# A change to a kernel

A Trainium2 kernel in Tile. Each change is traced through the code before it is run; then its result is given, and at the end why.

## The inputs

From the reference program:

~~~python
D_MODEL = 1024
BATCH = 1
SEQ = 512
DEPTH = 2
DEC_BATCH = 8
DEC_SEQ = 4
PAST_LEN = 2048
PAGE_SIZE = 128
HEAD_DIM = 64
SB_HEADS = 4
SB_WIDTH = SB_HEADS * HEAD_DIM
FOX_HEADS = 4
FOX_WIDTH = FOX_HEADS * HEAD_DIM
SSM_HEADS = 8
SSM_HEAD_DIM = 64
SSM_INNER = SSM_HEADS * SSM_HEAD_DIM
SSM_GROUPS = 2
SSM_STATE = 128
SSM_CONV = 4
SSM_CONV_DIM = SSM_INNER + 2 * SSM_GROUPS * SSM_STATE
SSM_CHUNK = 128
Q_BLOCK = 128
N_BRANCH = 3
FFN_HIDDEN = 4 * D_MODEL
RMS_EPS = 1e-6
NEG_INF = -1e30
DT_MIN = 0.001
DT_MAX = 0.1
SPLIT_SIZES = (SB_WIDTH, SB_WIDTH, SB_WIDTH, FOX_WIDTH, FOX_WIDTH, FOX_WIDTH, FOX_HEADS,
               SSM_INNER, SSM_CONV_DIM, SSM_HEADS, N_BRANCH * D_MODEL)
IN_WIDTH = sum(SPLIT_SIZES)
kernel_name = 'hybrid_stickbreak_ssd_fox_step'
~~~

The reference program's inputs, by name, type and shape:

~~~text
x_prompt: float32 [1, 512, 1024]
x_sample: float32 [8, 4, 1024]
cache_sb_k: float32 [2, 160, 128, 4, 64]
cache_sb_v: float32 [2, 160, 128, 4, 64]
cache_fox_k: float32 [2, 160, 128, 4, 64]
cache_fox_v: float32 [2, 160, 128, 4, 64]
cache_fox_logf: float32 [2, 160, 128, 4]
state_ssm: float32 [2, 8, 8, 64, 128]
state_conv: float32 [2, 8, 3, 1024]
page_table: int32 [8, 16]
norm1_g: float32 [2, 1024]
w_in: float32 [2, 1024, 6156]
b_forget: float32 [2, 4]
conv_w: float32 [2, 4, 1024]
conv_b: float32 [2, 1024]
dt_bias: float32 [2, 8]
a_log: float32 [2, 8]
d_skip: float32 [2, 8]
ssm_norm_g: float32 [2, 512]
w_sb_out: float32 [2, 256, 1024]
w_ssm_out: float32 [2, 512, 1024]
w_fox_out: float32 [2, 256, 1024]
w_o: float32 [2, 1024, 1024]
norm2_g: float32 [2, 1024]
w_up: float32 [2, 1024, 4096]
w_down: float32 [2, 4096, 1024]
final_norm_g: float32 [1024]
~~~

## The kernel

This version passes the check below. Parts that the changes do not touch are left out, as marked.

~~~python
from contextlib import ExitStack
import numpy as np
import concourse.bass as bass
import concourse.tile as tile
from concourse import mybir
F32 = mybir.dt.float32
F32R = mybir.dt.float32r
I32 = mybir.dt.int32
AF = mybir.ActivationFunctionType
OP = mybir.AluOpType
AX = mybir.AxisListType
PSUM = bass.MemoryType.PSUM
DRAM = bass.MemoryType.DRAM
P = 128
D = 1024
KD = D // P
DEPTH = 2
NP = 512
NB = 8
NQ = 4
NS = NB * NQ
T = NP + NS
TH = T // 2
PAST = 2048
PAGE = 128
NPG = PAST // PAGE
HD = 64
HALF = 4 * T
NEG = -1e30
EPS = 1e-6
COL_SB = 0
COL_FX = 768
COL_F = 1536
COL_Z = 1540
COL_XBC = 2052
COL_DT = 3076
COL_GATE = 3084
SLAB_SB, SLAB_FX, SLAB_SMALL, SLAB_Z, SLAB_XBC, SLAB_GATE = 0, 6, 12, 13, 17, 25
LR = NP + 3 + 7 * NB
LA = LR - 3
FFN = 4096
def _constants():
    cols, parts, at = {}, [], 0
    def add(name, a):
        nonlocal at
        b = np.zeros((P, a.shape[1]), np.float32)
        b[:a.shape[0]] = a
        cols[name] = (at, at + a.shape[1])
        parts.append(b)
        at += a.shape[1]
# ... lines 51 to 54 left out
    same = b[:, None] == b[None, :]
# ... lines 56 to 68 left out
    reset = np.ones((64, T))
    reset[:, NP::NQ] = 0.0
    reset[32:, 0:NP:P] = 0.0
    sm = (tb[:, None] == tb[None, :]) & (t[:, None] <= t[None, :])
    four = lambda m: np.tile(m, (4, 1))
    add("smneg", four(np.where(sm, 0.0, NEG)))
    add("last", four((tb[:, None] * NQ + NQ - 1) == t[None, :]))
    add("bmask", four(tb[:, None] == np.arange(NB)[None, :]))
    add("ymask", (r % 32 // NQ)[:, None] == 2 * np.arange(4)[None, :] + (r // 64)[:, None])
# ... lines 78 to 83 left out
    add("rep", np.tile(np.eye(P).reshape(P, 4, 1, 32), (1, 1, 4, 1)).reshape(P, 512))
# ... lines 85 to 87 left out
def _slabs(w, kb, n):
    depth, rows, columns = w.shape
    w = w.reshape(depth, rows // (kb * P), kb, P, columns // n, n)
    return np.ascontiguousarray(w.transpose(0, 1, 4, 3, 2, 5).reshape(depth, -1, P, kb * n))
PCOL, _at = {}, 0
# ... lines 93 to 96 left out
NPC = _at
def _params(inputs):
    g = {n: np.asarray(inputs[n]) for n in ("norm1_g", "norm2_g", "conv_w", "conv_b", "ssm_norm_g", "final_norm_g")}
    pc = np.concatenate([g[n].reshape(-1, P) for n in g]).T
    skip = np.asarray(inputs["d_skip"]).reshape(DEPTH, 4, 2)[:, :, np.arange(P) // 64].transpose(2, 0, 1)
    fb = np.zeros((P, DEPTH, 2), np.float32)
    fb[0:4, :, 0] = np.asarray(inputs["b_forget"]).T
    fb[32:40, :, 0] = np.asarray(inputs["dt_bias"]).T
    fb[32:40, :, 1] = np.asarray(inputs["a_log"]).T
    return np.ascontiguousarray(np.concatenate([pc, skip.reshape(P, -1), fb.reshape(P, -1)], 1))
def _layout(inputs):
# ... lines 108 to 111 left out
    for name, kb, n in (("w_o", KD, P), ("w_up", KD, P), ("w_down", 4, 2 * P), ("w_ssm_out", 4, 2 * P),
                        ("w_sb_out", 2, 4 * P), ("w_fox_out", 2, 4 * P)):
        out[name] = _slabs(np.asarray(inputs[name]), kb, n)
    x = np.concatenate([np.asarray(inputs["x_prompt"]).reshape(NP, D), np.asarray(inputs["x_sample"]).reshape(NS, D)])
    out["x"] = np.ascontiguousarray(x.reshape(2, TH, 2, 4, P).transpose(0, 2, 4, 3, 1))
    h0 = np.asarray(inputs["state_ssm"])
# ... lines 118 to 131 left out
def _restore(o):
    r = {n: o[n] for n in o if n[:2] in ("p_", "s_")}
    y = o["y"].transpose(0, 4, 1, 3, 2).reshape(T, D)
    r["y_prompt"], r["y_sample"] = y[:NP].reshape(1, NP, D), y[NP:].reshape(NB, NQ, D)
    for n in ("sb_k", "fox_k"):
        k = o[n].transpose(0, 3, 2, 1).reshape(DEPTH, T, 4, HD)
        r["p_" + n], r["s_" + n] = k[:, None, :NP], k[:, NP:].reshape(DEPTH, NB, NQ, 4, HD)
    r["p_ssm"] = o["p_state"].transpose(0, 2, 1).reshape(DEPTH, 1, 8, HD, P)
    r["s_ssm"] = o["s_state"].transpose(0, 1, 3, 4, 2).reshape(DEPTH, NB, 8, HD, P)
    c = o["conv"].transpose(0, 3, 2, 1).reshape(DEPTH, 27, D)
    r["p_conv"], r["s_conv"] = c[:, None, :3], c[:, 3:].reshape(DEPTH, NB, 3, D)
    return tuple(np.ascontiguousarray(r[n]) for n in _RETURNED)
def _trunk(ctx, tc, i, o, cc):
    nc = tc.nc
    act, dve, pool = nc.scalar, nc.vector, nc.gpsimd
    NPOOL = i["cache_sb_v"].shape[1]
    cst = ctx.enter_context(tc.tile_pool(name="cst", bufs=1))
    wp = ctx.enter_context(tc.tile_pool(name="wp", bufs=2))
    hp = ctx.enter_context(tc.tile_pool(name="hp", bufs=11))
    kvp = ctx.enter_context(tc.tile_pool(name="kvp", bufs=8))
    tr = ctx.enter_context(tc.tile_pool(name="tr", bufs=4))
    sm = ctx.enter_context(tc.tile_pool(name="sm", bufs=2))
    ps = ctx.enter_context(tc.tile_pool(name="ps", bufs=1, space=PSUM))
    dr = ctx.enter_context(tc.tile_pool(name="dr", bufs=2, space=DRAM))
    def half(dtype=F32):
        return hp.tile([P, HALF], dtype, tag="half", name="half")
    def blocks(t, n=4):
        return t[:, :n * T].rearrange("p (k t) -> p k t", t=T)
    class Feat:
        def __init__(self, n=KD, dtype=F32, now=True):
            self.n = n
            self.tiles = [blocks(half(dtype)) for _ in range(n // 4 if now else 0)]
        def at(self, k, t0, t1):
            return self.tiles[k // 4][:, k % 4, t0:t1]
    class Tokens:
        def __init__(self):
            self.tiles = [half()[:, :4 * T].rearrange("p (s k t) -> p s k t", s=2, t=TH) for _ in range(2)]
        def at(self, k, t0, t1):
            return self.tiles[k // 4][:, t0 // TH, k % 4]
    class View:
        def __init__(self, ap):
            self.ap, self.n = ap, ap.shape[1]
        def at(self, k, t0, t1):
            return self.ap[:, k, t0:t1]
    def kv(dtype=F32):
        return kvp.tile([P, 1024], dtype, tag="kv", name="kv")
    def trt():
        return tr.tile([P, 512], F32, tag="tr", name="tr", bufs=3)
    def tst():
        return tr.tile([P, 512], F32, tag="ts", name="ts", bufs=4)
    def gt():
        return tr.tile([P, TH], F32, tag="gt", name="gt", bufs=4)
    def rawt():
        return tr.tile([P, LR], F32, tag="raw", name="raw", bufs=5)
    BANKS = {"g": 2, "z": 2, "t": 1, "o": 1, "s": 1, "a": 1}
    def bank(tag):
        return ps.tile([P, 512], F32, tag=tag, name=tag, bufs=BANKS[tag])
    pe = {"t": 0.0}
    def mm(out, w, x, **kw):
        n = float(np.prod(x.shape[1:]))
        pe["t"] += n * (1 if x.dtype == F32R else 4) * out.shape[0] / P / 2400
        nc.tensor.matmul(out, w, x, **kw)
    def turned(out, x, one):
        pe["t"] += 0.1
        nc.tensor.transpose(out, x, one)
    def weave(*streams):
        live = [dict(g=g, n=n, a=a, b=b, done=0, at=0.0, cond=None) for g, n, a, b in streams]
# ... lines 199 to 212 left out
    def after(res, key):
        yield lambda: key in res
    def run(g):
        for _ in g:
            pass
    def some(g, n):
        for _ in range(n):
            yield next(g)
    def chain(*gs):
        for g in gs:
            yield from g
    act.preload_act_table_set("natural_log_exp_and_others")
    C = cst.tile([P, cc["reset"][0]], F32, name="C")
    x = Tokens()
    nc.sync.dma_start(x.tiles[0][:, 0], i["x"][0, 0])
    nc.scalar.dma_start(x.tiles[1][:, 0], i["x"][0, 1])
    nc.scalar.dma_start(C[:, P:2 * P], i["consts"][:, P:2 * P])
    PC = cst.tile([P, NPC + 6 * DEPTH], F32, name="PC")
    nc.scalar.dma_start(PC, i["params"])
    nc.gpsimd.dma_start(C[:, :P], i["consts"][:, :P])
    def cv(name, rows=P):
        a, b = cc[name]
        return C[:rows, a:b]
    ident, ones = cv("ident"), cv("ones")
    epsb = cst.tile([P, 1], F32, name="epsb")
    dve.memset(epsb, EPS)
    DSK = PC[:, NPC:NPC + 4 * DEPTH].rearrange("p (l k) -> p l k", l=DEPTH)
    FB = PC[:64, NPC + 4 * DEPTH:].rearrange("p (l n) -> p l n", l=DEPTH)
    sgnb = cst.tile([64, DEPTH], F32, name="sgnb")
    mulc = cst.tile([64, DEPTH], F32, name="mulc")
    idx = [cst.tile([P, 65], I32, name=f"idx{l}") for l in range(DEPTH)]
    def pc(name, l, k):
        c = PCOL[name, l] + k
        return PC[:, c:c + 1]
    def parameters():
        nc.sync.dma_start(C[:, 2 * P:], i["consts"][:, 2 * P:cc["reset"][0]])
        ptl = tr.tile([P, 65], I32, tag="ts", name="ptl", bufs=4)
        setup = trt()
# ... lines 251 to 265 left out
    lrows = i["cache_fox_logf"].rearrange("l n s h -> (l n) (s h)")
    def gather(dst, rows, index):
        nc.gpsimd.indirect_dma_start(dst, None, rows, bass.IndirectOffsetOnAxis(ap=index, axis=0))
    def halves():
        return ((0, 0, TH), (1, TH, T))
    def split(hi, lo, src):
        act.copy(hi, src)
        dve.tensor_tensor(lo, src, hi.bitcast(F32), op=OP.subtract)
    def wsplit(raw, kb, n, keep=False):
        if keep:
            hi, lo = [kv(F32R).rearrange("p (k c) -> p k c", k=kb) for _ in range(2)]
        else:
            hi = wp.tile([P, kb, n], F32R, tag="wh", name="wh")
            lo = wp.tile([P, kb, n], F32R, tag="wl", name="wl")
        act.copy(hi, raw)
        dve.tensor_tensor(lo, raw, hi.bitcast(F32), op=OP.subtract)
        return hi, lo
    def wslab(src, kb, n, keep=False):
        raw = wp.tile([P, kb, n], F32, tag="wr", name="wr", bufs=2)
        nc.sync.dma_start(raw, src.rearrange("p (k c) -> p k c", k=kb))
        return wsplit(raw, kb, n, keep)
    turn = {"n": 0, "tags": ("g",)}
# ... lines 288 to 300 left out
    def soft(u, src):
        act.activation(u, src, AF.Abs)
        act.activation(u, u, AF.Exp, scale=-1.0)
        act.activation(u, u, AF.Ln, bias=1.0)
    def sigmoid(out, src):
        soft(out, src)
        dve.scalar_tensor_tensor(out, src, 0.0, out, op0=OP.min, op1=OP.subtract)
        act.activation(out, out, AF.Exp)
    def softplus(out, src):
        soft(out, src)
        dve.scalar_tensor_tensor(out, src, 0.0, out, op0=OP.max, op1=OP.add)
    def rsqrt(acc, scale):
        rb = gt()
        act.activation(rb, acc, AF.Ln, scale=scale, bias=epsb)
        act.activation(rb, rb, AF.Exp, scale=-0.5)
        return rb
    def rstd(ssq, scale, n, tag="g"):
        acc = bank(tag)[:, :n]
        mm(acc, ones, ssq)
        return rsqrt(acc, scale)
    def sumsq(ssq, x, k, s):
        src = x.at(k, s * TH, (s + 1) * TH)
        if k == 0:
            act.activation(ssq, src, AF.Square)
        else:
            q = tst()[:, :TH]
            act.activation(q, src, AF.Square)
            dve.tensor_tensor(ssq, ssq, q, op=OP.add)
    def scaled(h, x, gname, l, rb, s):
        t0, t1 = s * TH, (s + 1) * TH
        for k in range(KD):
            u = gt()
            dve.scalar_tensor_tensor(u, x.at(k, t0, t1), pc(gname, l, k), rb, op0=OP.mult, op1=OP.mult)
            split(h[0].at(k, t0, t1), h[1].at(k, t0, t1), u)
    def norm(h, x, gname, l, ssqs, s):
        scaled(h, x, gname, l, rstd(ssqs[s], 1.0 / D, TH, "t"), s)
    def ssq_tiles():
        t = sm.tile([P, T], F32, tag="ssq", name="ssq", bufs=1)
        return t[:, :TH], t[:, TH:], t
    h = Feat(dtype=F32R), Feat(dtype=F32R)
    idle = tr.tile([P, 512], F32R, tag="tr", name="idle", bufs=3)
# ... lines 342 to 345 left out
    for s in range(2):
        acc = bank("t")[:, :TH]
        for k in range(KD):
            q = tst()[:, :TH]
            square = act.activation(q, x.at(k, s * TH, (s + 1) * TH), AF.Square)
            if s == 0:
                squared = square.ins
            if s == 0 and k == 3:
                with tc.issue_after(square.ins):
                    for u in range(2):
# ... lines 356 to 358 left out
    def qkv(res, l, col, h, ko, vo, vT, head):
        t = half()
        q = t[:, :2 * NP].rearrange("p (c t) -> p c t", t=NP)
        kT = t[:, 2 * NP:2 * NP + 2 * T].rearrange("p (c t) -> p c t", t=T)
        vn = tr.tile([P, 5, 256], F32, tag="vn", name="vn", bufs=2)
        qs = sm.tile([P, 2, NS], F32, tag="qs", name="qs")
        res.update(q=q, kT=kT, vn=vn, qs=qs)
        ws = []
        for m, s in [(m, s) for s in range(2) for m in range(head)] + [(m, s) for m in range(head, 6) for s in range(2)]:
# ... lines 368 to 370 left out
            for t0, t1 in ((s * TH, (s + 1) * TH),):
                a = unit(ws[m], 0, h, s)
                if m < 2:
                    act.mul(q[:, c, t0:min(t1, NP)], a[:, :min(t1, NP) - t0], 0.125)
                    if s:
                        act.mul(qs[:, c, :], a[:, NP - t0:], 0.125)
                elif m < 4:
                    act.copy(kT[:, c, t0:t1], a)
                else:
                    act.copy(vT[:, c, t0:t1], a)
                yield
        nc.sync.dma_start(o[ko][l], kT)
        for js in ((0, 1), (2, 3), (4,)):
            n = P if js[0] < 4 else NS
# ... lines 385 to 389 left out
            if js[0] < 4:
                yield
        nc.sync.dma_start(o["p_" + vo][l, 0].rearrange("(j p) h d -> p j (h d)", p=P), vn[:, :4, :])
        nc.sync.dma_start(o["s_" + vo][l].rearrange("b q h d -> (b q) (h d)"), vn[:NS, 4, :])
        res["whole"] = True
    def diag(ap, q0, fill, strict):
        pool.affine_select(ap, ap, pattern=[[-1, P]], compare_op=OP.is_gt if strict else OP.is_ge,
                           fill=fill, base=0, channel_multiplier=1)
    def sb_weights(w, z, n):
        softplus(w[:, :n], z[:, :n])
        diag(w[:, n - P:n], n - P, 0.0, True)
        dve.tensor_tensor_scan(w[:, n - 1::-1] if n == 512 else w[:, :n][:, ::-1],
                               w[:, :n][:, ::-1], w[:, :n][:, ::-1], 0.0, op0=OP.add, op1=OP.bypass)
        dve.tensor_tensor(w[:, :n], z[:, :n], w[:, :n], op=OP.subtract)
        diag(w[:, n - P:n], n - P, NEG, True)
        act.activation(w[:, :n], w[:, :n], AF.Exp)
    def fx_weights(w, z, n, cq, ck):
        dve.scalar_tensor_tensor(w[:, :n], z[:, :n], cq, ck[:, :n], op0=OP.add, op1=OP.subtract)
        diag(w[:, n - P:n], n - P, NEG, False)
        softmax(w[:, :n])
    def softmax(w):
        st = sm.tile([P, 2], F32, tag="st", name="st", bufs=4)
        dve.tensor_reduce(st[:, 0:1], w, axis=AX.X, op=OP.max, negate=True)
        act.activation(w, w, AF.Exp, bias=st[:, 0:1], accum_out=st[:, 1:2])
        dve.reciprocal(st[:, 1:2], st[:, 1:2])
        dve.tensor_scalar(w, w, st[:, 1:2], None, op0=OP.mult)
    def prompt_attention(r, y, weights):
        for c in range(2):
            wt = tr.tile([P, 2, 13 * P], F32, tag="pt", name="pt", bufs=1)
# ... lines 419 to 436 left out
            for k in range(4):
                for e in (1, 0):
                    mm(acc[64 * e:64 * e + 64, k * P:], r["vn"][:, k, (2 * c + e) * 64:(2 * c + e) * 64 + 64],
                       wt[:, e, 4 * k * P:(3 * k + 4) * P], start=k == 0, stop=k == 3)
            act.copy(y[:, c, :NP], acc)
        r["prompt"] = True
    def sample_queries(qs):
        Q = sm.tile([P, 640], F32, tag="Q", name="Q", bufs=1)
        Qs = Q[:, :512].rearrange("p (c u r) -> p c u r", c=4, u=4)
        Qn = Q[:, 512:].rearrange("p (c r) -> p c r", c=4)
        pool.memset(Q, 0.0)
        rep = trt()
        nc.sync.dma_start(rep, i["consts"][:, cc["rep"][0]:cc["rep"][1]])
        b = bank("s")
        for c in range(2):
            for u in range(4):
                mm(b[:, (c * 4 + u) * NS:(c * 4 + u + 1) * NS],
                   rep[:, u * P:(u + 1) * P], qs[:, c, :])
        msk = cv("qsel").unsqueeze(1).unsqueeze(2).to_broadcast([P, 2, 4, 4])
        for c in range(2):
            for u in range(4):
                e = u // 2
                dve.tensor_tensor(
                    Qs[:, c::2, u, e * 16:e * 16 + 16].rearrange("p g (q a) -> p g q a", q=4),
                    b[:, (c * 4 + u) * NS:(c * 4 + u + 1) * NS].rearrange("p (g a q) -> p g q a", g=2, q=4),
                    msk, op=OP.mult)
            for e in range(2):
                r = slice(64 * e, 64 * e + 64)
                act.copy(Qn[r, c::2, e * 16:e * 16 + 16].rearrange("p g (q a) -> p g q a", q=4),
                         qs[r, c, :].rearrange("p (g a q) -> p g q a", g=2, q=4))
        return Qs, Qn
    class Cached:
        def __init__(self, jobs, depth):
            self.jobs, self.tiles, self.depth = list(jobs), [], depth
        def ahead(self, n=None):
            while self.jobs and len(self.tiles) < (self.depth if n is None else n):
                t = kv()
                gather(t, *self.jobs.pop(0))
                self.tiles.append(t)
        def take(self, n):
            self.ahead(n)
            got, self.tiles = self.tiles[:n], self.tiles[n:]
            return got
    def key_jobs(l, kc, c):
        return [(krows[kc], idx[l][:, n:n + 1]) for n in range(8 * c, 8 * c + 8)]
    def value_jobs(l, vc, c):
        return [(vrows[vc], idx[l][:, n:n + 1]) for n in range(32 + NB * c, 32 + NB * (c + 1))]
    def chunk_scores(rows, Qs):
        zb = bank("s")
        for pg in range(4):
            kts = [t.rearrange("p (u j) -> p u j", u=8) for t in rows.take(2)]
            for u in range(4):
                for r in reversed(range(4)):
                    mm(zb[32 * r:32 * r + 32, pg * P:(pg + 1) * P], Qs[:, r, u, :],
                       kts[r // 2][:, (r % 2) * 4 + u, :], start=u == 0, stop=u == 3)
            rows.ahead()
            yield
        return zb
    def regrouped(col):
        b = bank("s")
        mm(b[:, :1], cv("regroup"), col)
        out = sm.tile([P, 1], F32, tag="regroup", name="regroup")
        dve.tensor_copy(out, b[:, :1])
        return out
    def chunk_values(rows, w, acc, first, last):
        wv = w.rearrange("p (n t) -> p t n", t=4)
        b = bank("s")
        for t in range(4):
            turned(b[:, t * P:(t + 1) * P], wv[:, t, :], ident)
        wt = tst()
        act.copy(wt, b)
        yield 1.5
        for g in range(2):
            vs = rows.take(4)
            rows.ahead()
            for t in range(4):
                for a in reversed(range(4)):
                    mm(acc[32 * a:32 * a + 32, g * 256:(g + 1) * 256], wt[:, t * P + a:(t + 1) * P:4],
                       vs[a][:, t * 256:(t + 1) * 256], start=first and t == 0, stop=t == 3 and (first or last and g == 1))
            yield
    def new_scores(Qn, kT):
        zn = bank("s")
        for r in range(4):
            mm(zn[32 * r:32 * r + 32, :NS], Qn[:, r, :], kT[:, r % 2, NP:])
        return zn[:, :NS]
    def new_values(w, vn, stop):
        b = bank("s")
        turned(b[:NS, :P], w, ident)
        wn = gt()[:NS, :P]
        act.copy(wn, b[:NS, :P])
        acc = bank("a")
        for a in range(4):
            mm(acc[32 * a:32 * a + 32, :], wn[:, a::4],
               vn[:NS, 4, :].unsqueeze(1).to_broadcast([NS, 2, 256]), start=True, stop=stop)
        return acc
    def sample_output(os_, y):
        b = bank("s")
        for u in range(4):
            turned(b[:, u * P:(u + 1) * P], os_[:, u * P:(u + 1) * P], ident)
        bv = b.rearrange("p (g c a k h q) -> p g c k h a q", g=2, c=2, a=4, k=2, h=4)
        ys = y[:, :, NP:].rearrange("p c (g n) -> p c g n", g=2)
        for c in range(2):
            for e in range(2):
                hr = slice(64 * e, 64 * e + 64)
                for g in range(2):
                    act.copy(ys[hr, c, g, :].rearrange("p (a q) -> p a q", q=4), bv[hr, g, c, g, 2 * c + e])
    def sb_sample(l, r, y):
        k, v = "cache_sb_k", "cache_sb_v"
        jobs = key_jobs(l, k, 3)
        for c in (2, 1, 0):
            jobs += key_jobs(l, k, c) + value_jobs(l, v, c + 1)
        rows = Cached(jobs + value_jobs(l, v, 0), 6)
        rows.ahead()
        Qs, Qn = sample_queries(r["qs"])
        zn = sm.tile([P, NS], F32, tag="zn", name="zn", bufs=1)
        act.copy(zn, new_scores(Qn, r["kT"]))
        sn = sm.tile([P, NS], F32, tag="sn", name="sn", bufs=1)
        softplus(sn, zn)
        dve.tensor_tensor(sn, sn, cv("sb01"), op=OP.mult)
        dve.tensor_tensor_scan(sn[:, ::-1], sn[:, ::-1], sn[:, ::-1], 0.0, op0=OP.add, op1=OP.bypass)
        dve.tensor_tensor(zn, zn, sn, op=OP.subtract)
        dve.tensor_tensor(zn, zn, cv("sbneg"), op=OP.add)
        act.activation(zn, zn, AF.Exp)
        later = sm.tile([P, 1], F32, tag="later", name="later")
        dve.tensor_copy(later, sn[:, 0:1])
        w = acc = None
        for c in (3, 2, 1, 0):
            zb = yield from chunk_scores(rows, Qs)
            z, sc = tst(), tst()
            act.copy(z, zb)
            softplus(sc, z)
            dve.tensor_tensor_scan(sc[:, ::-1], sc[:, ::-1], sc[:, ::-1], later, op0=OP.add, op1=OP.bypass)
            later = sm.tile([P, 1], F32, tag="later", name="later")
            dve.tensor_copy(later, sc[:, 0:1])
            dve.tensor_tensor(z, z, sc, op=OP.subtract)
            act.activation(z, z, AF.Exp)
            yield
            if c == 3:
                yield lambda: "whole" in r
                acc = new_values(zn, r["vn"], False)
            else:
                yield from chunk_values(rows, w, acc, False, False)
            w = z
        yield 5.0
        yield from chunk_values(rows, w, acc, False, True)
        out = tst()
        dve.tensor_copy(out, acc)
        sample_output(out, y)
        r["sample"] = True
    def fx_sample(l, r, y, sq):
        k, v = "cache_fox_k", "cache_fox_v"
        jobs = key_jobs(l, k, 0)
        for c in (1, 2, 3):
            jobs += key_jobs(l, k, c) + value_jobs(l, v, c - 1)
        rows = Cached(jobs + value_jobs(l, v, 3), 6)
        rows.ahead()
        Qs, Qn = sample_queries(r["qs"])
        ckd, tt, selh = cache_cums(l)
        cn, cq = fox_sample_cums(sq["new"], tt, selh)
        zn = sm.tile([P, NS], F32, tag="zn", name="zn", bufs=1)
        dve.scalar_tensor_tensor(zn, new_scores(Qn, r["kT"]), cq, cn, op0=OP.add, op1=OP.subtract)
        dve.tensor_tensor(zn, zn, cv("fxneg"), op=OP.add)
        def column(tag):
            return sm.tile([P, 1], F32, tag=tag, name=tag)
        least, total = column("low"), column("total")
        dve.tensor_reduce(least, zn, axis=AX.X, op=OP.max, negate=True)
        act.activation(zn, zn, AF.Exp, bias=least, accum_out=total)
        out = tst()
        w = scale = ck = None
        def values():
            acc = bank("a")
            yield from chunk_values(rows, w, acc, True, True)
            dve.scalar_tensor_tensor(out, out, regrouped(scale), acc, op0=OP.mult, op1=OP.add)
        for c in range(4):
            if c % 2 == 0:
                ck = kv()
                for g in range(2):
                    for h in range(4):
                        src = ckd[4 * g:4 * g + 4, h, c * 4:c * 4 + 8].rearrange("a g s -> a (g s)")
                        nc.sync.dma_start(ck[g * 64 + h * 16:g * 64 + h * 16 + 16, :],
                                          src.unsqueeze(0).to_broadcast([4, 4, 1024]))
            zb = yield from chunk_scores(rows, Qs)
            z = tst()
            dve.scalar_tensor_tensor(z, zb, cq, ck[:, (c % 2) * 512:(c % 2) * 512 + 512], op0=OP.add, op1=OP.subtract)
            was, least, part, new, sum_ = least, column("low"), column("part"), column("scale"), total
            total = column("total")
            dve.tensor_reduce(part, z, axis=AX.X, op=OP.max, negate=True)
            dve.tensor_tensor(least, was, part, op=OP.min)
            act.activation(new, was, AF.Exp, scale=-1.0, bias=least)
            act.activation(z, z, AF.Exp, bias=least, accum_out=part)
            dve.scalar_tensor_tensor(total, sum_, new, part, op0=OP.mult, op1=OP.add)
            yield
            if c == 0:
                dve.tensor_copy(out, new_values(zn, r["vn"], True))
            else:
                yield from values()
            w, scale = z, new
        yield 5.0
        yield from values()
        dve.reciprocal(total, total)
        dve.tensor_scalar(out, out, regrouped(total), None, op0=OP.mult)
        sample_output(out, y)
        r["sample"] = True
    def small_rows(res, l, h):
        w = wslab(i["w_in"][l, SLAB_SMALL], KD, P)
        rows = half()[:, :T]
        u = rawt()[:64, :T]
        v = rawt()[:64, :T]
        reset = half()[:64, :T]
        nc.sync.dma_start(reset, i["consts"][:64, cc["reset"][0]:cc["reset"][1]])
        for s, t0, t1 in halves():
            a = unit(w, 0, h, s)
            act.activation(u[:, t0:t1], a[:64], AF.Identity, scale=cv("fsgn", 64), bias=sgnb[:, l:l + 1])
            yield
        softplus(v, u)
        dve.tensor_scalar(u, v, mulc[:, l:l + 1], None, op0=OP.mult)
        dve.tensor_tensor_scan(rows[:64], reset, u, 0.0, op0=OP.mult, op1=OP.add)
        dve.tensor_copy(rows[64:96], u[:32])
        dve.tensor_copy(rows[96:128], v[32:64])
        dram = dr.tile([40, T], F32, tag="rowsd", name="rowsd")
        nc.sync.dma_start(dram, rows[:40])
        tok = sm.tile([P, 5, 32], F32, tag="tok", name="tok", bufs=1)
        for j in range(5):
            b = bank("t")
            chunk_turned(b[:, :P], rows, j)
            dve.tensor_copy(tok[:, j, :].rearrange("p (a b) -> p a b", b=8),
                            b[:, :P].rearrange("p (a b) -> p a b", b=32)[:, :, :8])
        with nc.allow_non_contiguous_dma(reason="four values per token"):
            nc.sync.dma_start(o["p_fox_logf"][l, 0].rearrange("(j p) h -> p j h", p=P), tok[:, :4, 16:20])
            nc.sync.dma_start(o["s_fox_logf"][l].rearrange("b q h -> (b q) h"), tok[:NS, 4, 16:20])
        new = sm.tile([4, NS], F32, tag="new", name="new")
        dve.tensor_copy(new, rows[:4, NP:])
        res.update(new=new, rowsd=dram, tok=tok)
    def cache_cums(l):
        tri = tst()[:, :2 * P]
        nc.sync.dma_start(tri, i["consts"][:, cc["ltri"][0]:cc["selh"][1]])
        lg = kv()[:, :512]
        gather(lg, lrows, idx[l][:, 64:65])
        lv = lg.rearrange("p (s h) -> p h s", h=4)
        cu = kv()[:, :512]
        c3 = cu.rearrange("p (h s) -> p h s", h=4)
        for h in range(4):
            dve.tensor_tensor_scan(c3[:, h, :], lv[:, h, :], lv[:, h, :], 0.0, op0=OP.add, op1=OP.bypass)
        tot = sm.tile([P, 8], F32, tag="tot", name="tot")
        dve.tensor_copy(tot[:, 0:4], c3[:, :, P - 1])
        b = bank("s")
        mm(b[:, 0:4], tri[:, :P], tot[:, 0:4])
        dve.tensor_copy(tot[:, 4:8], b[:, 0:4])
        for h in range(4):
            dve.tensor_scalar(c3[:, h, :], c3[:, h, :], tot[:, 4 + h:5 + h], None, op0=OP.add)
        dram = dr.tile([NB, 4, NPG, P], F32, tag="ckd", name="ckd")
        for h in range(4):
            nc.sync.dma_start(dram[:, h], c3[:, h, :])
        bt = bank("s")
        mm(bt[:4, :NB], tot[:, 0:4], cv("bones"))
        tt = sm.tile([4, NB], F32, tag="tt", name="tt")
        dve.tensor_copy(tt, bt[:4, :NB])
        return dram, tt, tri[:32, P:]
    def fox_sample_cums(new, tt, selh):
        cs = sm.tile([32, NS], F32, tag="cs", name="cs", bufs=1)
        dve.memset(cs, 0.0)
        dve.tensor_tensor(cs[:4].rearrange("p (b q) -> p b q", q=4),
                          new.rearrange("p (b q) -> p b q", q=4),
                          tt.unsqueeze(2).to_broadcast([4, NB, 4]), op=OP.add)
        b = bank("s")
        mm(b[:, :NS], selh, cs)
        cn = sm.tile([P, NS + 1], F32, tag="cn", name="cn", bufs=1)
        dve.tensor_copy(cn[:, :NS], b[:, :NS])
        tmp = sm.tile([P, NS], F32, tag="ctmp", name="ctmp", bufs=1)
        dve.tensor_tensor(tmp, cn[:, :NS], cv("pick"), op=OP.mult)
        dve.tensor_reduce(cn[:, NS:], tmp, axis=AX.X, op=OP.add)
        return cn[:, :NS], cn[:, NS:]
    def conv_state(l):
        cs = rawt()[:, :KD * 51].rearrange("p (k n) -> p k n", n=51)
        with nc.allow_non_contiguous_dma(reason="three values per batch and feature"):
            nc.sync.dma_start(cs[:, :, :24], i["state_conv"][l])
        return cs
    def samp(ap, off):
        return ap[:, off:off + 7 * NB].rearrange("p (b n) -> p b n", n=7)
    def xbc(res, l, h, cs):
        xa = Feat()
        res["xa"] = xa
        co = cs[:, :, 24:]
        for m in range(8):
            w = wslab(i["w_in"][l, SLAB_XBC + m], KD, P)
            raw = rawt()
            pool.memset(raw[:, :3], 0.0)
            rs = samp(raw, NP + 3)
            pool.tensor_copy(rs[:, :, :3], cs[:, m, :24].rearrange("p (b n) -> p b n", n=3))
            a = unit(w, 0, h, 0)
            act.copy(raw[:, 3:3 + TH], a)
            yield
            a = unit(w, 0, h, 1)
            act.copy(raw[:, 3 + TH:3 + NP], a[:, :NP - TH])
            act.copy(rs[:, :, 3:], a[:, NP - TH:].rearrange("p (b n) -> p b n", n=4))
            dve.tensor_copy(co[:, m, :3], raw[:, NP:NP + 3])
            dve.tensor_copy(co[:, m, 3:].rearrange("p (b n) -> p b n", n=3), rs[:, :, 4:])
            acc = rawt()
            act.activation(acc[:, :LA], raw[:, :LA], AF.Identity, scale=pc("conv_w", l, m), bias=pc("conv_b", l, m))
            for t in range(1, 4):
                dve.scalar_tensor_tensor(acc[:, :LA], raw[:, t:t + LA], pc("conv_w", l, t * 8 + m), acc[:, :LA],
                                         op0=OP.mult, op1=OP.add)
            s = raw
            sigmoid(s[:, :LA], acc[:, :LA])
            dst = xa.tiles[m // 4][:, m % 4]
            dve.tensor_tensor(dst[:, :NP], acc[:, :NP], s[:, :NP], op=OP.mult)
            b1 = NP + 3
            b2 = b1 + 7 * (NB - 1)
            q7 = lambda ap: ap[:, b1:b2].rearrange("p (b n) -> p b n", n=7)[:, :, :4]
            dve.tensor_tensor(dst[:, NP:T - 4].rearrange("p (b n) -> p b n", n=4), q7(acc), q7(s), op=OP.mult)
            dve.tensor_tensor(dst[:, T - 4:], acc[:, b2:b2 + 4], s[:, b2:b2 + 4], op=OP.mult)
            yield
        with nc.allow_non_contiguous_dma(reason="three values per batch and feature"):
            nc.sync.dma_start(o["conv"][l], co)
        res["conv"] = True
    def gate_unit(w, h, s, out):
        c = gt()
        act.copy(c, unit(w, 0, h, s))
        sigmoid(out, c)
        return c
    def zgate(res, l, h):
        yield lambda: "ssd" in res
        y = res["y"]
        for m in range(4):
            w = wslab(i["w_in"][l, SLAB_Z + m], KD, P)
            for s, t0, t1 in halves():
                sg = gt()
                c = gate_unit(w, h, s, sg)
                dve.tensor_tensor(sg, c, sg, op=OP.mult)
                dve.tensor_tensor(y[:, m, t0:t1], y[:, m, t0:t1], sg, op=OP.mult)
                yield
        res["gate"] = True
    def chunk_turned(out, x, j):
        if j < 4:
            turned(out, x[:, j * P:(j + 1) * P], ident)
        else:
            for p0 in range(0, P, NS):
                mm(out[p0:p0 + NS], x[:, NP:], ident)
    def heads(t, n):
        return t.rearrange("p (h l) -> p h l", l=n)
    def token_layout(xf, tok, j, te):
        x0, x1 = xf.tiles
        b = bank("g")
        for k in range(4):
            chunk_turned(b[:, k * P:(k + 1) * P], x0[:, k], j)
        xd = rawt()[:, :512]
        dtb = tok[:, j, 24:32].unsqueeze(2).to_broadcast([P, 8, 64])
        dve.tensor_tensor(xd.rearrange("p (h d) -> p h d", d=64), b.rearrange("p (h d) -> p h d", d=64),
                          dtb, op=OP.mult)
        b2 = bank("t")
        for k in range(2):
            chunk_turned(b2[:, k * P:(k + 1) * P], x1[:, k], j)
        bt = rawt()[:, :256]
        act.copy(bt, b2[:, :256])
        xe = rawt()[:, :512]
        pool.tensor_tensor(xe.rearrange("p (h d) -> p h d", d=64), xd.rearrange("p (h d) -> p h d", d=64),
                           te.unsqueeze(2).to_broadcast([P, 8, 64]), op=OP.mult)
        return xd, xe, bt
    def parted(x, name):
        c = cv(name)
        hi = rawt()[:, :x.shape[1]]
        act.copy(hi.bitcast(F32R), x)
        act.activation(hi, hi, AF.Identity, scale=c[:, 1:2])
        out = rawt()[:, :x.shape[1]].bitcast(F32R)
        dve.scalar_tensor_tensor(out, x, c[:, 0:1], hi, op0=OP.mult, op1=OP.add)
        return out
    def ssd_prompt(l, sq):
        x0, x1 = sq["xa"].tiles
        tok, dram = sq["tok"], sq["rowsd"]
        y = x0
        sq["y"] = y
        st = None
        for c in range(4):
            t0 = c * P
            ab = heads(kv(), P)
            nc.sync.dma_start(ab, dram[32:40, t0:t0 + P].partition_broadcast(P))
            seg = heads(kv(), P)
            acol = tok[:, c, 8:16].unsqueeze(2).to_broadcast([P, 8, P])
            dve.tensor_tensor(seg, ab, acol, op=OP.subtract)
            te = sm.tile([P, 16], F32, tag="te", name="te")
# ... lines 817 to 823 left out
            yield
            xd, xe, bt = token_layout(sq["xa"], tok, c, te[:, 0:8])
            yield
            b = bank("g")
# ... lines 828 to 851 left out
            ns = (rawt() if c < 3 else sm.tile([P, T], F32, tag="ssq", name="pst", bufs=1))[:, :512]
# ... lines 853 to 859 left out
            yield
        nc.sync.dma_start(o["p_state"][l], st)
        yield
    def ssd_sample(l, sq):
        def state(bh):
            t = kv().rearrange("p (b m) -> p b m", b=2)
            nc.sync.dma_start(t, i["state_ssm"][l, bh])
            return t
        x0, x1 = sq["xa"].tiles
        y, tok, dram = sq["y"], sq["tok"], sq["rowsd"]
        nxt = state(0)
        A = rawt()
        ab = heads(A[:, :256], NS)
        nc.sync.dma_start(ab, dram[32:40, NP:].partition_broadcast(P))
        seg = heads(A[:, 256:512], NS)
        acol = tok[:, 4, 8:16].unsqueeze(2).to_broadcast([P, 8, NS])
        dve.tensor_tensor(seg, ab, acol, op=OP.subtract)
        te = sm.tile([P, 16], F32, tag="te", name="te")
        pk = heads(gt()[:, :256], NS)
        dve.tensor_tensor(pk, seg, cv("last").unsqueeze(1).to_broadcast([P, 8, NS]), op=OP.mult)
        dve.tensor_reduce(te[:, 0:8], pk, axis=AX.X, op=OP.add)
        act.activation(te[:, 0:8], te[:, 0:8], AF.Exp)
        dve.tensor_tensor(seg, seg, cv("smneg").unsqueeze(1).to_broadcast([P, 8, NS]), op=OP.add)
        act.activation(seg, seg, AF.Exp)
        act.activation(ab, ab, AF.Exp)
        xd, xe, bt = token_layout(sq["xa"], tok, 4, te[:, 0:8])
        b = bank("g")
        for g in range(2):
            mm(b[:NS, g * NS:(g + 1) * NS], x1[:, g, NP:], x1[:, 2 + g, NP:])
        for g in range(2):
            hs = slice(4 * g, 4 * g + 4)
# ... lines 891 to 897 left out
        ts = sm.tile([P, 4, NS], F32, tag="tsum", name="tsum", bufs=1)
        act.copy(ts, yd)
        xe, bt = parted(xe, "xpart"), parted(bt, "bpart")
        ys = sm.tile([P, 256], F32, tag="ysum", name="ysum", bufs=1)
        yield
        for bh in range(4):
# ... lines 904 to 907 left out
            for bb in range(2):
                for g in range(2):
                    p0 = 64 * bb + 32 * g
                    mm(yo[p0:p0 + 32, :], x1[:, 2 + g, NP:], h0v[:, bb, g * 256:(g + 1) * 256])
            own = cv("ymask")[:, bh:bh + 1]
            if bh == 0:
                dve.tensor_scalar(ys, yo, own, None, op0=OP.mult)
            else:
                dve.scalar_tensor_tensor(ys, yo, own, ys, op0=OP.mult, op1=OP.add)
            bms = rawt()[:, :512].bitcast(F32R).rearrange("p (g n) -> p g n", g=2)
            for g in range(2):
                dve.tensor_tensor(bms[:, g].rearrange("p (b n) -> p b n", n=P),
# ... lines 920 to 922 left out
            for bb in range(2):
# ... lines 924 to 926 left out
                hv = h0v[:, bb].rearrange("p (h d) -> p h d", d=64)
                last = ab[:, :, (bh * 2 + bb) * NQ + NQ - 1]
                dve.tensor_tensor(hv, hv, last.unsqueeze(2).to_broadcast([P, 8, 64]), op=OP.mult)
                dve.tensor_tensor(h0v[:, bb], h0v[:, bb], b, op=OP.add)
                yield 1.5
            nc.sync.dma_start(o["s_state"][l, bh], h0v)
            yield
        yo = bank("o")[:, :4 * NS].rearrange("p (k t) -> p k t", t=NS)
# ... lines 935 to 942 left out
        for k in range(4):
            dve.scalar_tensor_tensor(y[:, k, NP:], x0[:, k, NP:], DSK[:, l, k:k + 1], ts[:, k, :],
                                     op0=OP.mult, op1=OP.add)
        sq["ssd"] = True
    def ssm_norm(l, sq):
        yield lambda: "gate" in sq
        y = sq["y"]
        out = [Feat(4, F32R), Feat(4, F32R)]
        for s, t0, t1 in halves():
            for g in range(2):
# ... lines 953 to 957 left out
                for k in (2 * g, 2 * g + 1):
                    u = gt()
                    dve.scalar_tensor_tensor(u, y[:, k, t0:t1], pc("ssm_norm_g", l, k), rb, op0=OP.mult, op1=OP.mult)
                    split(out[0].at(k, t0, t1), out[1].at(k, t0, t1), u)
        sq["out"] = out
    def gate_slab(l, br, m):
        return wslab(i["w_in"][l, SLAB_GATE + br * KD + m], KD, P)
    def first_gates(l, br, h, mixed, ms):
        for m in ms:
            if m % 4 == 0:
                mixed.tiles.append(blocks(half()))
            w = gate_slab(l, br, m)
            for s, t0, t1 in halves():
                gate_unit(w, h, s, mixed.at(m, t0, t1))
                yield
    def first_branch(l, wname, kb, y, mixed, wait):
        yield from wait
        y = y()
        per = 8 // kb
        for m in range(KD):
            if m % per == 0:
                w = wslab(i[wname][l, m // per], kb, per * P)
            for s, t0, t1 in halves():
                b = unit(w, (m % per) * P, y, s)
                dve.tensor_tensor(mixed.at(m, t0, t1), mixed.at(m, t0, t1), b, op=OP.mult)
                yield
    def mix(l, br, wname, kb, y, h, mixed, wait=(), out=None, gates=None):
        per = 8 // kb
        def project(m, s, sg):
            t0, t1 = s * TH, (s + 1) * TH
            b = unit(w["b"], (m % per) * P, y, s)
            dve.tensor_tensor(sg, sg, b, op=OP.mult)
            if out is None:
                dve.tensor_tensor(mixed.at(m, t0, t1), mixed.at(m, t0, t1), sg, op=OP.add)
            else:
                dve.tensor_tensor(sg, mixed.at(m, t0, t1), sg, op=OP.add)
                split(out[0].at(m, t0, t1), out[1].at(m, t0, t1), sg)
# ... lines 995 to 997 left out
        for m, s in order:
            if gates and m < gates.n:
                sg = gates.at(m, s * TH, (s + 1) * TH)
            else:
                if s == 0:
                    w["g"] = gate_slab(l, br, m)
                sg = gt()
                gate_unit(w["g"], h, s, sg)
            if (m, s) == order[1]:
                yield from wait
                y = y()
            if todo:
                project(*todo.pop())
            if s == 0 and m % 4 == 0:
                for f in out or ():
                    f.tiles.append(blocks(half(F32R)))
            if s == 0 and m % per == 0:
                w["b"] = wslab(i[wname][l, m // per], kb, per * P)
            todo.append((m, s, sg))
            yield
        project(*todo.pop())
    def branch(y, c0):
        t = half(F32R)[:, :4 * T].rearrange("p (k t) -> p k t", t=T)
        out = View(t[:, 0:2]), View(t[:, 2:4])
        for _, t0, t1 in halves():
            for k in range(2):
                split(out[0].at(k, t0, t1), out[1].at(k, t0, t1), y[:, c0 + k, t0:t1])
        return out
    def mlp(l, h, x, ssqs, ready):
        for f in range(8):
            u = Feat(4, F32R), Feat(4, F32R)
            def up(w, m, s):
                t0, t1 = s * TH, (s + 1) * TH
                a = unit(w, 0, h, s)
                r = gt()
                act.activation(r, a, AF.Relu)
                act.activation(r, r, AF.Square)
                split(u[0].at(m, t0, t1), u[1].at(m, t0, t1), r)
            def down(w, m, s):
                t0, t1 = s * TH, (s + 1) * TH
                b = unit(w, (m % 2) * P, u, s)
                dve.tensor_tensor(x.at(m, t0, t1), x.at(m, t0, t1), b, op=OP.add)
                if f == 7:
                    sumsq(ssqs[s], x, m, s)
            for ms in ((0, 1, 2), (3,)) if f == 0 else ((0, 1), (2, 3)):
                w = [wslab(i["w_up"][l, 4 * f + m], KD, P, n > 1)
                     for n, m in enumerate(ms)]
                for s in range(2):
                    for n, m in enumerate(ms):
                        up(w[n], m, s)
            w = {}
            def slab(m):
                w[m // 2] = wslab(i["w_down"][l, 4 * f + m // 2], 4, 2 * P, f == 7)
            if f < 7:
                for m in range(KD):
                    if m % 2 == 0:
                        slab(m)
                    for s in range(2):
                        down(w[m // 2], m, s)
            else:
                for s in range(2):
                    for m in range(KD):
                        if s == 0 and m % 2 == 0:
                            slab(m)
                        down(w[m // 2], m, s)
                        if s == 1 and m == 1:
                            ready(0)
        ready(1)
    for l in range(DEPTH):
        if l:
            xd = dr.tile([2, P, 4, T], F32, tag="xd", name="xd")
            for u in range(2):
                nc.sync.dma_start(xd[u], x.tiles[u])
        sb, fx, sq = {}, {}, {}
        y = blocks(half())
        gsb = qkv(sb, l, SLAB_SB, h, "sb_k", "sb_v", y[:, 0:2], 3)
        gfx = qkv(fx, l, SLAB_FX, h, "fox_k", "fox_v", y[:, 2:4], 2)
        if l:
            turn["tags"] = ("g",)
        if l:
            run(some(gsb, 8))
        else:
            with tc.issue_after(squared):
                run(some(gsb, 3))
            run(some(gsb, 3))
            parameters()
            run(some(gsb, 2))
        cs = conv_state(l)
        ssb = sb_sample(l, sb, y[:, 0:2])
        ckp = {}
        def fxw(w, z, n, hd, b):
            if hd % 2 == 0 and b == 0:
                ckp["t"] = kv().rearrange("p (h t) -> p h t", h=2)
                nc.sync.dma_start(ckp["t"], sq["rowsd"][hd:hd + 2, :NP].partition_broadcast(P))
            fx_weights(w, z, n, sq["tok"][:, b, hd:hd + 1], ckp["t"][:, hd % 2, :])
        sfx = fx_sample(l, fx, y[:, 2:4], sq)
        mixed, fg = Feat(now=False), Feat(4, now=False)
        main = chain(gsb, small_rows(sq, l, h), xbc(sq, l, h, cs), gfx, first_gates(l, 1, h, mixed, range(5)),
                     zgate(sq, l, h), first_gates(l, 1, h, mixed, range(5, KD)),
                     first_branch(l, "w_ssm_out", 4, lambda: sq["out"], mixed, after(sq, "out")),
                     mix(l, 0, "w_sb_out", 2, lambda: branch(y, 0), h, mixed,
                         chain(after(sb, "prompt"), after(sb, "sample"))),
                     first_gates(l, 2, h, fg, range(4)))
        weave((main, 112, 0, 112),
              (chain(after(sq, "conv"), ssd_prompt(l, sq), ssd_sample(l, sq), ssm_norm(l, sq)), 35, 32, 55),
              (chain(after(sb, "whole"), prompt_attention(sb, y[:, 0:2], lambda w, z, n, hd, b: sb_weights(w, z, n))),
               25, 15, 55),
              (ssb, 35, 1, 59),
              (chain(after(fx, "whole"), after(sq, "tok"), after(sb, "sample"), after(sq, "ssd"), sfx), 35, 60, 104),
              (chain(after(fx, "whole"), after(sq, "tok"), prompt_attention(fx, y[:, 2:4], fxw)), 25, 60, 96))
        turn["tags"] = ("g", "z")
        m2 = Feat(now=False), Feat(now=False)
        run(mix(l, 2, "w_fox_out", 2, lambda: branch(y, 2), h, mixed, out=m2, gates=fg))
        x = Feat()
        for u in range(2):
            if l:
                nc.sync.dma_start(x.tiles[u], xd[u])
            else:
                for s in range(2):
                    nc.sync.dma_start(x.tiles[u][:, :, s * TH:(s + 1) * TH], i["x"][s, u])
        ssqs = ssq_tiles()
        h = Feat(now=False), Feat(now=False)
        def merge(w, m, s):
            t0, t1 = s * TH, (s + 1) * TH
            a = unit(w, 0, m2, s)
            dve.tensor_tensor(x.at(m, t0, t1), x.at(m, t0, t1), a, op=OP.add)
            sumsq(ssqs[s], x, m, s)
        ws = {}
        for m in range(4):
            w = wslab(i["w_o"][l, m], KD, P)
            for s in range(2):
                merge(w, m, s)
        for s in range(2):
            for m in range(4, KD):
                if s == 0:
                    ws[m] = wslab(i["w_o"][l, m], KD, P, True)
                merge(ws[m], m, s)
                if s == 1 and m == 4:
                    for u in range(2):
                        h[u].tiles += [blocks(half(F32R)) for _ in range(2)]
                    norm(h, x, "norm2_g", l, ssqs, 0)
        norm(h, x, "norm2_g", l, ssqs, 1)
        ssqs = ssq_tiles()
        if l + 1 < DEPTH:
            hn = Feat(now=False), Feat(now=False)
            def ready(s):
                if s == 0:
                    for u in range(2):
                        hn[u].tiles += [blocks(half(F32R)) for _ in range(2)]
                norm(hn, x, "norm1_g", l + 1, ssqs, s)
            mlp(l, h, x, ssqs, ready)
            h = hn
            continue
        def ready(s):
            t0, t1 = s * TH, (s + 1) * TH
            rb = rstd(ssqs[s], 1.0 / D, TH, "t")
            for u in range(2):
                ot = half()[:, :4 * TH].rearrange("p (k t) -> p k t", t=TH)
                for k in range(4):
                    f, g = x.at(4 * u + k, t0, t1), pc("final_norm_g", 0, 4 * u + k)
                    if k == 2:
                        act.mul(ot[:, k], f, g)
                        pool.tensor_tensor(ot[:, k], ot[:, k], rb, op=OP.mult)
                    else:
                        dve.scalar_tensor_tensor(ot[:, k], f, g, rb, op0=OP.mult, op1=OP.mult)
                    if k % 2:
                        (nc.sync if u else nc.scalar).dma_start(o["y"][s, u, :, k - 1:k + 1], ot[:, k - 1:k + 1])
        mlp(l, h, x, ssqs, ready)
_INS = ["x", "cache_sb_k", "cache_sb_v", "cache_fox_k", "cache_fox_v", "cache_fox_logf", "state_ssm", "state_conv",
        "page_table", "w_in", "w_sb_out", "w_ssm_out", "w_fox_out", "w_o", "w_up", "w_down", "params"]
_OUTS = [("y", (2, 2, P, 4, TH)), ("sb_k", (DEPTH, P, 2, T)), ("fox_k", (DEPTH, P, 2, T)),
         ("p_state", (DEPTH, P, 512)), ("s_state", (DEPTH, 4, P, 2, 512)), ("conv", (DEPTH, P, 8, 27))]
for _g, _b, _t in (("p_", 1, NP), ("s_", NB, NQ)):
    _OUTS += [(_g + "sb_v", (DEPTH, _b, _t, 4, HD)), (_g + "fox_v", (DEPTH, _b, _t, 4, HD)),
              (_g + "fox_logf", (DEPTH, _b, _t, 4))]
_RETURNED = ["y_prompt", "y_sample"] + [_g + n for _g in ("p_", "s_") for n in (
    "sb_k", "sb_v", "fox_k", "fox_v", "fox_logf", "ssm", "conv")]
def kernel(**inputs):
    import concourse.bacc as _bacc
    from concourse.bass_utils import run_bass_kernel_spmd as _run
# ... lines 1178 to 1181 left out
    for name in _INS + ["consts"]:
        a = consts if name == "consts" else laid[name] if name in laid else np.ascontiguousarray(inputs[name])
        arrays[f"in_{name}_dram"] = a
        ins[name] = nc.dram_tensor(f"in_{name}_dram", a.shape, mybir.dt.from_np(a.dtype), kind="ExternalInput").ap()
    for n, (name, shape) in enumerate(_OUTS):
        outs[name] = nc.dram_tensor(f"out_{n}_dram", shape, F32, kind="ExternalOutput").ap()
# ... lines 1188 to 1193 left out
~~~

## The check

Each version is built for the chip and then run in the instruction-level simulator with its race detector on. The run must end, and the outputs must be finite and agree with the reference within bounds. A version can fail by a data race, a semaphore race, a deadlock, NaN or inf, wrong values, a read of memory that it has not written, or a refusal by the build. The simulator fills memory that was never written with NaN and refuses most reads of bytes that still belong to an earlier tile. Tile gives a tile its slot at its first write; tiles of one tag take their slots in the order in which the code first writes them, while other ready work may be reordered; a deadlock over slots is found when the kernel is built.

## Change 1, to the kernel above

~~~diff
--- before.py
+++ after.py
@@ -588,7 +588,7 @@
         jobs = key_jobs(l, k, 0)
         for c in (1, 2, 3):
             jobs += key_jobs(l, k, c) + value_jobs(l, v, c - 1)
-        rows = Cached(jobs + value_jobs(l, v, 3), 6)
+        rows = Cached(jobs + value_jobs(l, v, 3), 7)
         rows.ahead()
         Qs, Qn = sample_queries(r["qs"])
         ckd, tt, selh = cache_cums(l)
@@ -631,10 +631,11 @@
             else:
                 yield from values()
             w, scale = z, new
+        dve.reciprocal(total, total)
+        last = regrouped(total)
         yield 5.0
         yield from values()
-        dve.reciprocal(total, total)
-        dve.tensor_scalar(out, out, regrouped(total), None, op0=OP.mult)
+        dve.tensor_scalar(out, out, last, None, op0=OP.mult)
         sample_output(out, y)
         r["sample"] = True
     def small_rows(res, l, h):
@@ -1086,10 +1087,11 @@
         ssb = sb_sample(l, sb, y[:, 0:2])
         ckp = {}
         def fxw(w, z, n, hd, b):
-            if hd % 2 == 0 and b == 0:
-                ckp["t"] = kv().rearrange("p (h t) -> p h t", h=2)
-                nc.sync.dma_start(ckp["t"], sq["rowsd"][hd:hd + 2, :NP].partition_broadcast(P))
-            fx_weights(w, z, n, sq["tok"][:, b, hd:hd + 1], ckp["t"][:, hd % 2, :])
+            if hd == 0 and b == 0:
+                for j in range(4):
+                    ckp[j] = rawt()[:, :NP]
+                    nc.sync.dma_start(ckp[j], sq["rowsd"][j, :NP].partition_broadcast(P))
+            fx_weights(w, z, n, sq["tok"][:, b, hd:hd + 1], ckp[hd])
         sfx = fx_sample(l, fx, y[:, 2:4], sq)
         mixed, fg = Feat(now=False), Feat(4, now=False)
         main = chain(gsb, small_rows(sq, l, h), xbc(sq, l, h, cs), gfx, first_gates(l, 1, h, mixed, range(5)),
~~~

### Trace

1. The hunks, in the diff's order.
   - Hunk 1, `fx_sample`: `Cached(..., 6)` becomes `Cached(..., 7)`. It touches pool `kvp`, tag `kv`, `bufs=8`, tiles [128, 1024] F32, filled by gathers on the gpsimd queue.
   - Hunk 2, end of `fx_sample`: `dve.reciprocal(total, total)` and `regrouped(total)` move ahead of the last `values()`. It touches tags `total` and `regroup` (pool `sm`, `bufs=2`) and PSUM tag `s` (one bank).
   - Hunk 3, `fxw`: two `kv` tiles, one per pair of heads, become four `rawt` tiles (tag `raw`, `bufs=5`, [128, LR] cut to 512), each loaded from one row of `rowsd`; the lookup becomes `ckp[hd]`.

2. Hunk 1, first trip. The generator starts with
   `jobs = key_jobs(l, k, 0)`, which is `range(0, 8)`, eight jobs. The following `for c in (1, 2, 3)` appends further keys and values behind them.
   `rows.ahead()` runs `while self.jobs and len(self.tiles) < (self.depth if n is None else n)`, so it calls `kv()` and `gather` seven times. The seven tiles K0 to K6 are keys for chunk c=0, pages 0 to 6. Each has its own slot from its gather on. Before the change there were six.

3. Who reads K0 to K6? The only consumer of `rows` keys is `chunk_scores`: `kts = [... for t in rows.take(2)]`, then `mm(zb[32 * r:...], Qs[:, r, u, :], kts[r // 2]...)`. For c=0 that means K0 and K1 at pg=0, K2 and K3 at pg=1, and so on. No other line touches them, so no `kv` slot of these seven is released until a matmul into `zb` of c=0 has read it.

4. Between that `ahead` and the first `chunk_scores`, what else takes the `kv` tag? `sample_queries` takes `sm`, `tr` and bank `s` only. `cache_cums(l)` then does
   `lg = kv()[:, :512]` with `gather(lg, lrows, idx[l][:, 64:65])`, and
   `cu = kv()[:, :512]`, first written by `dve.tensor_tensor_scan(c3[:, h, :], lv[:, h, :], lv[:, h, :], ...)` at h=0.
   A slice of a `kv()` tile still takes a whole slot of the tag. The count by the first write of `cu`: 7 keys + `lg` + `cu` = 9, against `bufs=8`. Before the change it was 6 + 1 + 1 = 8, an exact fit, which explains the constant 6.

5. Question: can one of the eight earlier holders leave before `cu` is written?
   - `lg`: its readers are the four scans, each of which writes `cu`. The h=0 scan is itself the first write of `cu`; the h=3 scan is the last read of `lg`. So `lg` cannot be freed first.
   - K0 or any other key: needs a matmul into `zb`. `zb = bank("s")`, and `BANKS` gives `"s": 1`. Other ready work may be reordered, so these matmuls might seem able to run early, since their operands `Qs` and K0, K1 do not depend on `cu`. The test is the order within tag `s`.

6. Tag `s` after `sample_queries`, in code order: `b` in `cache_cums` (`mm(b[:, 0:4], tri[:, :P], tot[:, 0:4])`), `bt` (`mm(bt[:4, :NB], tot[:, 0:4], cv("bones"))`), `b` in `fox_sample_cums`, the `new_scores` bank, and only then the `zb` of c=0. Tiles of one tag are first written in code order, so `zb` comes after `b`. That `b` needs `tot`, written by `dve.tensor_copy(tot[:, 0:4], c3[:, :, P - 1])`, and `c3` is `cu`. So `zb` cannot be written before `cu`.

7. The cycle closes inside this one stream:
   - `cu` waits for a slot of `kv`;
   - the slots are held by K0 to K6 and `lg`;
   - `lg` is released only after the scans that write `cu`;
   - K0 and K1 are released only after the matmuls into `zb`;
   - `zb` waits for `b` of `cache_cums`, which waits for `tot`, which waits for `cu`.
   Other streams can only hold further `kv` slots (for example `state` in `ssd_sample`, `ab` and `seg` in `ssd_prompt`, none by necessity here); they cannot add a ninth. Could another tile's release help? All eight slots belong to the seven keys and `lg` even when nothing else is live, so no. This occurs already at l=0, on the first resumption of `sfx`, whatever the weave does.

8. Does hunk 3 relieve it? It takes the `ckp` tiles out of `kv`, which helps other moments, but the nine tiles of step 4 contain no `ckp` tile. The freed slot was never a permanent one either: the old `ckp` tile was released by prompt attention itself.

9. Hunk 2. Does moving the reciprocal change a value? `total` after the loop is the last `column("total")`, complete after c=3's `scalar_tensor_tensor`. The last `values()` uses `scale`, not `total`, so the order does not matter numerically. `regrouped(total)` yields `last` (tag `regroup`), then `regrouped(scale)` inside `values()` needs a second tile; `sm` has `bufs=2`, and the regroup tiles of c=1 to c=3 have their last read in earlier `values()` calls. Two live, two slots: it fits. Bank `s` is taken and read back by `dve.tensor_copy(out, b[:, :1])` before the next bank is needed. This hunk is sound.

10. Hunk 3, values. `fx_weights` uses `ck[:, :n]` with n up to 512, and `ckp[hd]` is [128, 512], loaded from `sq["rowsd"][j, :NP]`, the same row that `ckp["t"][:, hd % 2, :]` held for that head. `rowsd` is written by `nc.sync.dma_start(dram, rows[:40])`; rows 0 to 3 are the forget cumulatives. The writer precedes the reader through `after(sq, "tok")`. The first call must be hd=0, b=0 for `ckp[0]` to exist; the loop in `prompt_attention` is left out, and the earlier guard `hd % 2 == 0 and b == 0` relied on the same start for each pair.

11. Hunk 3, slots. Four `raw` tiles are held over much of the fox prompt attention, leaving one of five. `token_layout` wants `xd`, `bt` and `xe` together. If that work were woven in behind these four, it would wait on the attention, and whether the attention also waits on it depends on left-out lines (`prompt_attention`, `weave`, `ssd_prompt`). This stays a possibility only; the weave figures (60 to 96 against 32 to 55) place the SSM stream earlier.

12. Weighing. Steps 4 to 7 give a slot cycle that holds on every schedule, since it uses only the fixed count of nine `kv` tiles against eight, the order of first writes within tag `s`, and what the tiles' reads and writes need (`lg`, `cu`, `tot`, `b`). The `raw` pressure of step 11 is merely possible and of the same kind. Hunk 2 and the values of hunk 3 raise no fault on the printed lines. The forecast is a deadlock over slots of tag `kv`, found while the kernel is built, at the first write of `cu` in `cache_cums`.

Verdict before the run: it deadlocks (chance of passing: 3 in 100).

### Result

The version deadlocked.

~~~text
DeadlockException: Deadlock detected!
Tile cs_15996 (needed by I-15997, InstMemset from kernel.py::698) is waiting for a slot of tag 'cs' (without tag= or offset=, a tile's tag is its name) of pool 'sm' (bufs=1); all of that tag's slots are held by cs_4331.
Tile Q_12249 (needed by I-12250, InstMemset from kernel.py::447) is waiting for a slot of tag 'Q' (without tag= or offset=, a tile's tag is its name) of pool 'sm' (bufs=1); all of that tag's slots are held by Q_4277.
Tile kv_4308 (needed by I-4309, InstTensorScalarPtr from kernel.py::680) is waiting for a slot of tag 'kv' (without tag= or offset=, a tile's tag is its name) of pool 'kvp' (bufs=8); all of that tag's slots are held by kv_4249, kv_4253, kv_4257, kv_4261, kv_4265, kv_4269, kv_4273, kv_4304.
Tile g_5168 (needed by I-5169, InstMatmult from kernel.py::193) is waiting for a slot of tag 'g' (without tag= or offset=, a tile's tag is its name) of pool 'ps' (bufs=2); all of that tag's slots are held by g_4956, g_5062.
Tile wh_5348 (needed by I-5350, InstTensorCopy from kernel.py::280) is waiting for a slot of tag 'wh' (without tag= or offset=, a tile's tag is its name) of pool 'wp' (bufs=2); all of that tag's slots are held by wh_4989, wh_5206.
Tile wr_5605 (needed by I-5606, InstDMACopy from kernel.py::285) is waiting for a slot of tag 'wr' (without tag= or offset=, a tile's tag is its name) of pool 'wp' (bufs=2); all of that tag's slots are held by wr_5346, wr_5459.
If the tiles on a line above must be live at the same time, raise bufs= for their tag or give some of them another tag.
  line 1190, in kernel: with tile.TileContext(nc, schedule_with_timeline_sim=True) as tc:
~~~

## Trying a fix

Steps 4 to 7 found this fault. The message's `kv_4308` is `cu`, needed by the scan at kernel.py::680; `kv_4249` to `kv_4273` are the seven keys and `kv_4304` is `lg`, filling `bufs=8`. Only the opening prefetch must shrink; depth seven can follow.

~~~diff
--- before.py
+++ after.py
@@ -590,5 +590,5 @@
             jobs += key_jobs(l, k, c) + value_jobs(l, v, c - 1)
         rows = Cached(jobs + value_jobs(l, v, 3), 7)
-        rows.ahead()
+        rows.ahead(6)
         Qs, Qn = sample_queries(r["qs"])
         ckd, tt, selh = cache_cums(l)
~~~

Six keys, `lg` and `cu` make exactly eight. The first `ck` can reuse the slot of `lg`; afterwards seven prefetched rows and one `ck` again fill eight, while taken rows leave through the matmuls that read them. The second `ck` follows the last reader of the first. The hidden risk is the four `raw` tiles of `fxw`, but `zgate` waits for `"ssd"` first, so those demands likely do not overlap badly. Chance of passing: 88 in 100.

The patched version passed the check.

The run confirms that opening with six gathers removes the deadlock while `Cached` keeps depth 7; nothing was run on a chip. That cures the fault and gives up only the seventh gather's start before `cache_cums`. "Only the opening prefetch must shrink" is too strong: taking `cu` from another tag would also lower the count. That the `raw` demands do not overlap badly rested on left-out lines of `weave`. The wait in `zgate` does not order them: the stream of fox prompt attention waits only for `"whole"` in `fx` and `"tok"` in `sq`, and `gfx` stands before `zgate` in `main`.

## Why change 1 failed

The rule comes from the stated slot behaviour: a tile takes its slot at its first write and keeps it until its last use, and tiles of one tag are first written in code order. So every `kv` tile first written before the first key can be read has to fit beside the prefetched ones, unless an earlier one can leave. Depth 6 protected the kernel before the change: 6 + 1 + 1 = 8.

On a chip. The build stops while the instructions are being ordered, so no program exists and nothing reaches a chip.

The trace in hindsight. Steps 4 to 7 decided it, and the run bears out their count. Two details need correcting; the conclusion depends on neither. Step 2 says "pages 0 to 6": the jobs take index columns 0 to 6, and `chunk_scores` uses two tiles for each of four values of `pg`, so the seven tiles span `pg` 0 to 3. Step 4's list of `kv` takers before the first `chunk_scores` leaves out `ck = kv()` at c=0, which comes after `cu` and can use the slot that `lg` leaves.

Step 10's start at hd=0 and step 11's `raw` pressure rested on left-out lines. The patched version keeps the four `rawt` tiles in `fxw` and the moved `regrouped(total)`, so together with depth 7 they neither blocked the build nor spoiled the values under the check.

To carry over. When a prefetch depth is raised, add the prefetched tiles to every other tile of that tag that must be first written before the first prefetched one can be consumed and cannot reuse a slot freed by then, and compare the sum with `bufs`. Slices such as `kv()[:, :512]` count as whole slots.
